# Sharing the one-hot gating of the gate-matrix expansion between VectorE and ScalarE, with a four-slot second one-hot buffer

A Trainium2 kernel in raw Bass, reviewed for correctness before it was run.

## The reference

~~~python
import math
import jax, jax.numpy as jnp
from jax import lax
import numpy as np
D_MODEL = 1024
BATCH = 1
SEQ = 128
DEPTH = 2
DEC_BATCH = 1
DEC_SEQ = 512
PAST_LEN = 128
GRID_W = 64
Q_BLOCK = 128
ROPE_THETA = 10000.0
DIFF_HEADS = 4
DIFF_HEAD_DIM = 64
DIFF_V_DIM = 2 * DIFF_HEAD_DIM
DIFF_QK_WIDTH = DIFF_HEADS * 2 * DIFF_HEAD_DIM
DIFF_WIDTH = DIFF_HEADS * DIFF_V_DIM
GQA_HEADS = 8
GQA_KV_HEADS = 2
GQA_HEAD_DIM = 64
GQA_GROUP = GQA_HEADS // GQA_KV_HEADS
GQA_WIDTH = GQA_HEADS * GQA_HEAD_DIM
GQA_KV_WIDTH = GQA_KV_HEADS * GQA_HEAD_DIM
FOURIER_GROUPS = 4
FOURIER_GROUP_DIM = 128
FOURIER_WIDTH = FOURIER_GROUPS * FOURIER_GROUP_DIM
N_BRANCH = 3
BRANCH_WIDTH = 512
IN_SIZES = (DIFF_QK_WIDTH, DIFF_QK_WIDTH, DIFF_WIDTH, GQA_WIDTH, GQA_KV_WIDTH, GQA_KV_WIDTH,
            FOURIER_WIDTH, N_BRANCH * D_MODEL)
IN_COLS = sum(IN_SIZES)
PEER_HEADS = 8
PEER_KEYS = 128
PEER_EXPERTS = PEER_KEYS * PEER_KEYS
PEER_QUERY_DIM = 128
PEER_HALF = PEER_QUERY_DIM // 2
PEER_TOPK = 16
PEER_CHUNK = 128
DEEPNORM_ALPHA = (2 * DEPTH) ** 0.25
DEEPNORM_BETA = (8 * DEPTH) ** -0.25
LN_EPS = 1e-6
kernel_name = 'hybrid_diffusion_prefix_trunk_step'
def layer_norm(x, g=None, b=None):
    xf = x.astype(jnp.float32)
    mu = jnp.mean(xf, -1, keepdims=True)
    xc = xf - mu
    y = xc * lax.rsqrt(jnp.mean(xc * xc, -1, keepdims=True) + LN_EPS)
    if g is not None:
        y = y * g.astype(jnp.float32) + b.astype(jnp.float32)
    return y.astype(x.dtype)
def rms_norm(x, g):
    xf = x.astype(jnp.float32)
    y = xf * lax.rsqrt(jnp.mean(xf * xf, -1, keepdims=True) + LN_EPS) * g.astype(jnp.float32)
    return y.astype(x.dtype)
def axial_rope(n_tokens, dim):
    n_rows = n_tokens // GRID_W
    row = jnp.repeat(jnp.arange(n_rows), GRID_W).astype(jnp.float32)
    col = jnp.tile(jnp.arange(GRID_W), n_rows).astype(jnp.float32)
    n_freq = dim // 4
    freqs = ROPE_THETA ** (-jnp.arange(n_freq, dtype=jnp.float32) / n_freq)
    ang = jnp.concatenate([row[:, None] * freqs, col[:, None] * freqs], -1)
    return jnp.cos(ang), jnp.sin(ang)
def apply_rope(x, cos, sin):
    xp = x.astype(jnp.float32).reshape(x.shape[:-1] + (x.shape[-1] // 2, 2))
    xe, xo = xp[..., 0], xp[..., 1]
    c, s = cos[None, :, None, :], sin[None, :, None, :]
    out = jnp.stack([xe * c - xo * s, xe * s + xo * c], -1).reshape(x.shape)
    return out.astype(x.dtype)
def sweep_query_blocks(block_fn, q):
    b, s = q.shape[0], q.shape[1]
    nb = s // Q_BLOCK
    qb = jnp.moveaxis(q.reshape((b, nb, Q_BLOCK) + q.shape[2:]), 1, 0)
    out = jnp.moveaxis(lax.map(block_fn, qb), 0, 1)
    return out.reshape((b, s) + out.shape[3:])
def diff_attention(q, k, v, lam):
    scale = DIFF_HEAD_DIM ** -0.5
    def block(qb):
        s = jnp.einsum('bqhmd,bkhmd->bhmqk', qb, k).astype(jnp.float32) * scale
        a = jax.nn.softmax(s, axis=-1)
        w = (a[:, :, 0] - lam * a[:, :, 1]).astype(v.dtype)
        return jnp.einsum('bhqk,bkhd->bqhd', w, v)
    return sweep_query_blocks(block, q)
def gqa_attention(q, k, v):
    scale = GQA_HEAD_DIM ** -0.5
    def block(qb):
        s = jnp.einsum('bqhgd,bkhd->bhgqk', qb, k).astype(jnp.float32) * scale
        a = jax.nn.softmax(s, axis=-1).astype(v.dtype)
        return jnp.einsum('bhgqk,bkhd->bqhgd', a, v)
    return sweep_query_blocks(block, q)
def fourier_mix(z):
    f = jnp.fft.fft2(z.astype(jnp.float32), axes=(1, 3), norm='ortho')
    return jnp.real(f).astype(z.dtype)
def token_mixer(h, lp, rope, ctx_kv):
    b, s, _ = h.shape
    z = h @ lp['w_in']
    splits = np.cumsum(IN_SIZES)[:-1].tolist()
    dq, dk, dv, gq, gk, gv, fz, gz = jnp.split(z, splits, axis=-1)
    dq = dq.reshape(b, s, DIFF_HEADS, 2, DIFF_HEAD_DIM)
    dk = dk.reshape(b, s, DIFF_HEADS, 2 * DIFF_HEAD_DIM)
    dv = dv.reshape(b, s, DIFF_HEADS, DIFF_V_DIM)
    gq = rms_norm(gq.reshape(b, s, GQA_KV_HEADS, GQA_GROUP, GQA_HEAD_DIM), lp['q_norm_g'])
    gk = rms_norm(gk.reshape(b, s, GQA_KV_HEADS, GQA_HEAD_DIM), lp['k_norm_g'])
    gv = gv.reshape(b, s, GQA_KV_HEADS, GQA_HEAD_DIM)
    own_kv = (dk, dv, gk, gv)
    dk_att = dk.reshape(b, s, DIFF_HEADS, 2, DIFF_HEAD_DIM)
    gk_att = gk
    if rope is not None:
        cos, sin = rope
        dq = apply_rope(dq.reshape(b, s, 2 * DIFF_HEADS, DIFF_HEAD_DIM), cos, sin).reshape(dq.shape)
        dk_att = apply_rope(dk_att.reshape(b, s, 2 * DIFF_HEADS, DIFF_HEAD_DIM), cos, sin).reshape(dk_att.shape)
        gq = apply_rope(gq.reshape(b, s, GQA_HEADS, GQA_HEAD_DIM), cos, sin).reshape(gq.shape)
        gk_att = apply_rope(gk, cos, sin)
    dv_att, gv_att = dv, gv
    if ctx_kv is not None:
        cdk, cdv, cgk, cgv = ctx_kv
        p = cdk.shape[1]
        dk_att = jnp.concatenate([dk_att, cdk.reshape(b, p, DIFF_HEADS, 2, DIFF_HEAD_DIM)], 1)
        dv_att = jnp.concatenate([dv_att, cdv], 1)
        gk_att = jnp.concatenate([gk_att, cgk], 1)
        gv_att = jnp.concatenate([gv_att, cgv], 1)
    lam_init = lp['lam_init']
    lam_vec = lp['diff_lam'].astype(jnp.float32)
    lam = (jnp.exp(jnp.sum(lam_vec[0] * lam_vec[1])) - jnp.exp(jnp.sum(lam_vec[2] * lam_vec[3]))
           + lam_init)
    d_o = diff_attention(dq, dk_att, dv_att, lam)
    d_o = (rms_norm(d_o, lp['diff_norm_g']) * (1.0 - lam_init)).reshape(b, s, DIFF_WIDTH)
    g_o = gqa_attention(gq, gk_att, gv_att).reshape(b, s, GQA_WIDTH)
    f_o = fourier_mix(fz.reshape(b, s, FOURIER_GROUPS, FOURIER_GROUP_DIM)).reshape(b, s, FOURIER_WIDTH)
    branches = jnp.stack([d_o, g_o, f_o], axis=2)
    y = jnp.einsum('bsnc,ncd->bsnd', branches, lp['w_branch'])
    gates = jax.nn.sigmoid(gz.reshape(b, s, N_BRANCH, D_MODEL))
    out = jnp.sum(gates * y, axis=2) @ lp['w_out']
    return out, own_kv
def peer_ffn(h, lp):
    b, s, d = h.shape
    t = b * s
    x = h.reshape(t, d)
    q = (x @ lp['peer_wq']).reshape(t, PEER_HEADS, 2, PEER_HALF)
    sc = jnp.einsum('thpd,hpnd->thpn', q, lp['peer_subkeys']).astype(jnp.float32)
    sv, si = lax.top_k(sc, PEER_TOPK)
    cand = (sv[:, :, 0, :, None] + sv[:, :, 1, None, :]).reshape(t, PEER_HEADS, PEER_TOPK * PEER_TOPK)
    cidx = (si[:, :, 0, :, None] * PEER_KEYS + si[:, :, 1, None, :]).reshape(t, PEER_HEADS, PEER_TOPK * PEER_TOPK)
    top_v, top_p = lax.top_k(cand, PEER_TOPK)
    experts = jnp.take_along_axis(cidx, top_p, axis=-1)
    gates = jax.nn.softmax(top_v, axis=-1).astype(h.dtype)
    u_tab, v_tab = lp['peer_u'], lp['peer_v']
    def chunk(args):
        xc, ec, gc = args
        act = jax.nn.gelu(jnp.einsum('cd,chkd->chk', xc, u_tab[ec]), approximate=False)
        return jnp.einsum('chk,chkd->cd', gc * act, v_tab[ec])
    n = t // PEER_CHUNK
    out = lax.map(chunk, (x.reshape(n, PEER_CHUNK, d),
                          experts.reshape(n, PEER_CHUNK, PEER_HEADS, PEER_TOPK),
                          gates.reshape(n, PEER_CHUNK, PEER_HEADS, PEER_TOPK)))
    return out.reshape(b, s, d)
def trunk_layer(x, mod, lp, rope, ctx_kv):
    sh1, sc1, g1, sh2, sc2, g2 = jnp.split(mod, 6, axis=-1)
    h = layer_norm(x) * (1.0 + sc1) + sh1
    mix, own_kv = token_mixer(h, lp, rope, ctx_kv)
    x = layer_norm(DEEPNORM_ALPHA * x + g1 * mix, lp['ln_g'][0], lp['ln_b'][0])
    h = layer_norm(x) * (1.0 + sc2) + sh2
    x = layer_norm(DEEPNORM_ALPHA * x + g2 * peer_ffn(h, lp), lp['ln_g'][1], lp['ln_b'][1])
    return x, own_kv
def setup_inputs(seed: int = 0) -> dict:
    key = jax.random.key(seed)
    ks = jax.random.split(key, 24)
    def nrm(k, shape, scale):
        return jax.random.normal(k, shape, jnp.float32) * scale
    d = D_MODEL
    return {
        'x_prompt': nrm(ks[0], (BATCH, SEQ, d), 1.0),
        'x_sample': nrm(ks[1], (DEC_BATCH, DEC_SEQ, d), 1.0),
        'cache_diff_k': nrm(ks[2], (DEC_BATCH, DEPTH, PAST_LEN, DIFF_HEADS, 2 * DIFF_HEAD_DIM), 1.0),
        'cache_diff_v': nrm(ks[3], (DEC_BATCH, DEPTH, PAST_LEN, DIFF_HEADS, DIFF_V_DIM), 1.0),
        'cache_gqa_k': nrm(ks[4], (DEC_BATCH, DEPTH, PAST_LEN, GQA_KV_HEADS, GQA_HEAD_DIM), 1.0),
        'cache_gqa_v': nrm(ks[5], (DEC_BATCH, DEPTH, PAST_LEN, GQA_KV_HEADS, GQA_HEAD_DIM), 1.0),
        'c': nrm(ks[6], (DEC_BATCH, d), 1.0),
        'c_ctx': nrm(ks[7], (d,), 1.0),
        'w_mod': nrm(ks[8], (DEPTH, d, 6 * d), 0.5 * d ** -0.5),
        'b_mod': nrm(ks[9], (DEPTH, 6 * d), 0.01),
        'w_in': nrm(ks[10], (DEPTH, d, IN_COLS), d ** -0.5),
        'diff_lam': nrm(ks[11], (DEPTH, 4, DIFF_HEAD_DIM), 0.1),
        'diff_norm_g': 1.0 + nrm(ks[12], (DEPTH, DIFF_V_DIM), 0.01),
        'q_norm_g': 1.0 + nrm(ks[13], (DEPTH, GQA_HEAD_DIM), 0.01),
        'k_norm_g': 1.0 + nrm(ks[14], (DEPTH, GQA_HEAD_DIM), 0.01),
        'w_branch': nrm(ks[15], (DEPTH, N_BRANCH, BRANCH_WIDTH, d), DEEPNORM_BETA * BRANCH_WIDTH ** -0.5),
        'w_out': nrm(ks[16], (DEPTH, d, d), DEEPNORM_BETA * d ** -0.5),
        'ln_g': 1.0 + nrm(ks[17], (DEPTH, 2, d), 0.01),
        'ln_b': nrm(ks[18], (DEPTH, 2, d), 0.01),
        'peer_wq': nrm(ks[19], (DEPTH, d, PEER_HEADS * PEER_QUERY_DIM), d ** -0.5),
        'peer_subkeys': nrm(ks[20], (DEPTH, PEER_HEADS, 2, PEER_KEYS, PEER_HALF), PEER_HALF ** -0.5),
        'peer_u': nrm(ks[21], (DEPTH, PEER_EXPERTS, d), d ** -0.5),
        'peer_v': nrm(ks[22], (DEPTH, PEER_EXPERTS, d), DEEPNORM_BETA),
    }
def reference(x_prompt, x_sample, cache_diff_k, cache_diff_v, cache_gqa_k, cache_gqa_v, c, c_ctx,
              w_mod, b_mod, w_in, diff_lam, diff_norm_g, q_norm_g, k_norm_g, w_branch, w_out,
              ln_g, ln_b, peer_wq, peer_subkeys, peer_u, peer_v):
    def layer_params(l):
        return {'w_in': w_in[l], 'diff_lam': diff_lam[l], 'diff_norm_g': diff_norm_g[l],
                'q_norm_g': q_norm_g[l], 'k_norm_g': k_norm_g[l], 'w_branch': w_branch[l],
                'w_out': w_out[l], 'ln_g': ln_g[l], 'ln_b': ln_b[l], 'peer_wq': peer_wq[l],
                'peer_subkeys': peer_subkeys[l], 'peer_u': peer_u[l], 'peer_v': peer_v[l],
                'lam_init': 0.8 - 0.6 * math.exp(-0.3 * l)}
    xp = x_prompt
    dk_list, dv_list, gk_list, gv_list = [], [], [], []
    for l in range(DEPTH):
        lp = layer_params(l)
        mod = (jax.nn.silu(c_ctx) @ w_mod[l] + b_mod[l])[None, None, :]
        xp, (dk, dv, gk, gv) = trunk_layer(xp, mod, lp, None, None)
        dk_list.append(dk); dv_list.append(dv); gk_list.append(gk); gv_list.append(gv)
    new_diff_k = jnp.stack(dk_list, axis=1)
    new_diff_v = jnp.stack(dv_list, axis=1)
    new_gqa_k = jnp.stack(gk_list, axis=1)
    new_gqa_v = jnp.stack(gv_list, axis=1)
    rope = axial_rope(x_sample.shape[1], DIFF_HEAD_DIM)
    xs = x_sample
    for l in range(DEPTH):
        lp = layer_params(l)
        mod = (jax.nn.silu(c) @ w_mod[l] + b_mod[l])[:, None, :]
        ctx_kv = (cache_diff_k[:, l], cache_diff_v[:, l], cache_gqa_k[:, l], cache_gqa_v[:, l])
        xs, _ = trunk_layer(xs, mod, lp, rope, ctx_kv)
    return (xp, xs, new_diff_k, new_diff_v, new_gqa_k, new_gqa_v)
_drawn_inputs = setup_inputs
def setup_inputs(seed=0):
    import zlib
    import numpy as np
    out = dict(_drawn_inputs(seed))
    spreads = {}
    factors = {'cache_diff_k': 7.599,
     'cache_diff_v': 7.265,
     'cache_gqa_k': 8.0,
     'cache_gqa_v': 8.0,
     'b_mod': 3.993,
     'diff_lam': 8.0,
     'diff_norm_g': 8.0,
     'q_norm_g': 8.0,
     'k_norm_g': 5.68}
    for name, (base, spread) in spreads.items():
        noise = np.random.default_rng([zlib.crc32(name.encode()), seed]).standard_normal(out[name].shape)
        drawn = base * np.exp(spread * noise) if base else spread * noise
        out[name] = __import__('jax').numpy.asarray(drawn.astype(out[name].dtype))
    for name, factor in factors.items():
        out[name] = (out[name] * factor).astype(out[name].dtype)
    return out
~~~

## The kernel before

This version passed the check below.

Parts that the change does not touch are left out, as marked.

~~~python
from contextlib import ExitStack
from dataclasses import dataclass
import concourse.bass as bass
from concourse import mybir
from concourse.alu_op_type import AluOpType as ALU
F32 = mybir.dt.float32
F32R = mybir.dt.float32r
U32 = mybir.dt.uint32
BF16 = mybir.dt.bfloat16
ACT = mybir.ActivationFunctionType
AX = mybir.AxisListType
P = 128
D = 1024
KC = D // P
LAYERS = 2
NT = 5
T = NT * P
TILES = ((0, 1), (2, 3, 4))
FIRST = (0, 2)
COLS = (2 * P, 3 * P)
HEADS = 8
TOPK = 16
KEYS = 128
ALPHA = float((2 * LAYERS) ** 0.25)
EPS = 1e-6
SCALE = 64.0 ** -0.5
LOWEST = -3.0e38
RING = 4
SLOT = 2048
MOD1, DFT = 0, 35
MODS_AFTER = (2, 2, 0, 2, 2, 0, 2, 2, 2, 2, 0)
COLUMNS_AFTER = {2: 2, 5: 3, 8: 4, 10: 5}
IN_SLOT = [8 + k + sum(MODS_AFTER[:k]) for k in range(11)]
MOD2_SLOT = [IN_SLOT[k] + 1 + n for k in range(11) for n in range(MODS_AFTER[k])]
assert sorted(IN_SLOT + MOD2_SLOT) == list(range(8, DFT)) and len(MOD2_SLOT) == 16
HALF = 3
MERGE_A, OUT_A = 37, 55
MERGE_B, WQA, MERGE_B2, OUT_B, SUB, WQB, WQC, PEER = 59, 62, 66, 81, 85, 86, 90, 94
NB = KEYS // 2
PER_LAYER = PEER + 2 * NB
# ... lines 41 to 46 left out
POSITION = [n % RING for n in range(MERGE_A)] \
# ... lines 48 to 50 left out
FILLS = [POSITION.count(p) for p in range(RING + 1)]
N_STD = 13
N_MOD = 24
N_COL = 6
N_HT = 15
N_HTV = 5
N_XT = 20
N_IN = 11
N_Z = 5 * N_IN
N_BLK = 4
N_TR = 18
N_F = 5
UNITS = 8
N_UNIT = NT * UNITS
PAIR_STEPS = N_UNIT // 2
TILE_PAIRS = UNITS // 2
N_T = 3 * TILE_PAIRS + 6 * (PAIR_STEPS - TILE_PAIRS)
N_BR = NT
N_MG = 48
N_OUT = 20
N_MHI = 32
N_MLO = 24
N_OLO = 8
N_MT = 2 * KC
N_Q = 12
NS = 2
ND = NT - NS
TD = ND * P
D0 = NS * P
QUADS = P // 4
N_QUAD = ND * QUADS
N_SPLIT = 2 * NB
PARAM_DMAS = 4
EXPERTS = KEYS * KEYS
RECTANGLES = ((0, 1, 16), (1, 2, 8), (3, 4, 4), (7, 9, 2))
PAIRS = sum(n * w for _, n, w in RECTANGLES)
# ... lines 87 to 89 left out
PHASES = 2 * NS
GB = 8
PER_TURN = 16
TURNS = P // PER_TURN
N_GATHER = PHASES * P
EARLY = 8
C_ID, C_IOTA, C_COS, C_SIN, C_NSIN, C_ROPEC, C_ROPES, C_ONE, C_LAM, C_BASE, C_SEL = 0, 128, 256, 384, 512, 640, 768, 896, 1024, 1028, 1030
NCONST = 1032
# ... lines 98 to 115 left out
def trunk(nc, weights, u_rows, v_rows, consts, x_in, cond, bcol, rows, lnrows, cache_k, cache_v, x_wait,
          y, new_dk, new_dv, new_gk, new_gv, gate_matrix):
    ctx = ExitStack()
    with ctx:
        def sem(name):
            return ctx.enter_context(nc.semaphore(name))
        slab_floats = 53200
        slab_at = -(-nc.sbuf_base // 32) * 32
        ctx.enter_context(nc.sbuf_tensor("slab", [P, slab_floats], F32))
# ... lines 125 to 201 left out
        mtmp, t = at("mtmp", [T], t)
        oall, _ = at("oall", [NT, 512], z_at)
        mT, t = of_group("mT", KC, k_at)
        sq_out, _ = at("sq_out", [2560], k_at + KC * COLS[0])
        brT, _ = of_group("brT", 8, q_at)
        diag, _ = at("diag", [2, KC, P], t)
        x_mix = x
        lnr, t = at("lnr", [2, D], t)
        otmp, t = at("otmp", [2, 256], t)
        assert t <= f_at
        mT_lo, _ = of_group("mT_lo", KC, k_at, F32R)
        brT_hi, _ = of_group("brT_hi", 8, q_at, F32R)
        fT_hi, _ = of_group("fT_hi", 4, f_at, F32R)
        mT_hi = [[h[g][:, c, :] for h in (brT_hi, fT_hi) for c in range(4)] for g in range(2)]
        gate1, _ = at("gate1", [2, D], tmp_at + 3840)
        mrow, _ = at("mrow", [1024], slab_floats - 1024)
        o = arena
        stg, o = at("stg", [2, NB, 2, 64], o)
        xn2, _ = at("xn2", [ND, D], arena)
        q2_at = o
        qT2, o = at("qT2", [8, T], o)
        oh_at = o
        ohA, _ = at("ohA", [4, 4, P], o)
        work, o = at("work", [16, P], o)
        ohB, _ = at("ohB", [2, 4, P], o)
        cand_at = o
        cand, o = at("cand", [8, 256], o)
        pairs, t = at("pairs", [HEADS, PAIRS], cand_at)
        whole, t = at("whole", [11, P], t, U32)
        assert t <= o
        score_at = o
        sif16, _ = at("sif16", [16, TOPK, TOPK], score_at, BF16)
        cand16, _ = at("cand16", [16, TOPK, TOPK], cand_at, BF16)
        o = score_at + 16 * P
        qcur2, _ = at("qcur2", [8, P], ring_at + POSITION[SUB] * SLOT + 1024)
        sv, o = at("sv", [16, TOPK], o)
        si, o = at("si", [16, TOPK], o, U32)
        sif, o = at("sif", [16, TOPK], o)
        pv, o = at("pv", [8, TOPK], o)
        pi, o = at("pi", [8, TOPK], o, U32)
        pif, _ = at("pif", [2, P], o, BF16)
        o = o + P
        idx, o = at("idx", [3, P], o)
        idxT, o = at("idxT", [3, P], o)
        pw, o = at("pw", [8, TOPK], o)
        pm, o = at("pm", [16], o)
        qT2_a, _ = at("qT2_a", [8, 2 * P], k_at)
        keys_a, _ = at("keys_a", [HEADS, P], f_at)
        work_a, _ = at("work_a", [16, P], q_at)
# ... lines 251 to 298 left out
        ident = const[:, C_ID:C_ID + P]
        iota = const[:, C_IOTA:C_IOTA + P]
        ropec = const[:, C_ROPEC:C_ROPEC + P].rearrange("p (t f) -> p t f", t=4)
        ropes = const[:, C_ROPES:C_ROPES + P].rearrange("p (t f) -> p t f", t=4)
        PS = ctx.enter_context(nc.psum_tensor("PS", [P, 8 * 512], F32))
# ... lines 304 to 359 left out
        mhi_ready = sem("mhi_ready")
        mlo_ready = sem("mlo_ready")
        olo_ready = sem("olo_ready")
        keys_full = sem("keys_full")
        mT_hi_ready = sem("mT_hi_ready")
        mT_lo_ready = sem("mT_lo_ready")
        mg_full = sem("mg_full")
        sg_ready = sem("sg_ready")
        mg_done = sem("mg_done")
        out_full = sem("out_full")
        out_done = sem("out_done")
        q_full = sem("q_full")
        q_ready = sem("q_ready")
        qcur2_ready = sem("qcur2_ready")
        sc_full = sem("sc_full")
        score_ready = sem("score_ready")
        best_ready = sem("best_ready")
        sif_ready = sem("sif_ready")
        sif16_ready = sem("sif16_ready")
        exp_ready = sem("exp_ready")
        idx_ready = sem("idx_ready")
        idxT_full = sem("idxT_full")
        idxT_ready = sem("idxT_ready")
        oh_ready = sem("oh_ready")
        quad_full = sem("quad_full")
        quad_ready = sem("quad_ready")
        tile_expanded = sem("tile_expanded")
        g_stored = [sem(f"g_stored{i}") for i in range(2)]
        g_early = sem("g_early")
        hhi_ready = sem("hhi_ready")
        hlo_ready = sem("hlo_ready")
        hi_ready = sem("hi_ready")
        split_ready = sem("split_ready")
        h_full = sem("h_full")
        gelu_ready = sem("gelu_ready")
        g_loaded = [sem(f"g_loaded{i}") for i in range(2)]
        weighed = sem("weighed")
        W_hi_ready = sem("W_hi_ready")
        W_ready = sem("W_ready")
        v_full = sem("v_full")
        acc_taken = sem("acc_taken")
        htok_full = sem("htok_full")
        htok_ready = sem("htok_ready")
        got_full = [sem(f"got_full{i}") for i in range(GB)]
        got_used = sem("got_used")
        sidx_ready = sem("sidx_ready")
        picked_ready = sem("picked_ready")
        picked_act = sem("picked_act")
        layer_done = sem("layer_done")
# ... lines 409 to 433 left out
        BRANCHES = (2, 0, 1)
# ... lines 435 to 448 left out
        def _(sp):
            def load(l, n):
                sp.dma_start(slot_at(n),
                             weights[bass.ds(l * PER_LAYER + n, 1)].rearrange("o p f -> (o p) f")
                             ).then_inc(slot_full[POSITION[n]], 16)
            with sp.Fori(0, LAYERS) as l:
                for n in range(PEER + RING):
                    if n < RING:
# ... lines 457 to 464 left out
                    if n == WQA:
                        sp.wait_ge(out_full, layer_at(l, N_OUT, 8))
                        sp.dma_start(keys_a[:, :, :].rearrange("p h n -> p (h n)"),
                                     weights[bass.ds(l * PER_LAYER + SUB, 1), :, 0:HEADS * P].rearrange("o p f -> (o p) f")
                                     ).then_inc(keys_full, 16)
                    load(l, n)
                def load_g(b, u):
                    sp.dma_start(G[:, u, :, :, :].rearrange("p g j t -> p (g j t)"),
                                 gate_matrix[bass.ds(b, 1)].rearrange("o p n -> (o p) n")
                                 ).then_inc(g_loaded[u], 16)
                sp.wait_ge(g_stored[0], layer_at(l, 16 * ND, 16 * ND))
# ... lines 476 to 480 left out
                load(l, PEER + RING)
                with sp.Fori(0, NB // 2 - 2) as i:
                    for u in range(4):
                        b2 = u // 2
# ... lines 485 to 488 left out
                        sp.dma_start(ring[:, (RING + 1 + u) % RING, :],
                                     weights[bass.ds(l * PER_LAYER + i * 4 + (PEER + RING + 1 + u), 1)]
                                     .rearrange("o p f -> (o p) f")
                                     ).then_inc(slot_full[(RING + 1 + u) % RING], 16)
# ... lines 493 to 571 left out
        def _(pe):
# ... lines 573 to 579 left out
            with pe.Fori(0, LAYERS) as l:
# ... lines 581 to 779 left out
                def gate_rows(w):
# ... lines 781 to 785 left out
                    for s in range(2):
                        for h in range(2):
                            last = mm(bank(4 + 2 * s + h), const[:, C_ONE:C_ONE + P], diag[:, s, 4 * h:4 * h + 4, :],
                                      start=True, stop=True)
                    last.then_inc(row_full, 1)
# ... lines 791 to 798 left out
                def merge(group, j):
                    pos, half, dc = j // 8, j % 8 // 4, j % 4
                    n = BRANCHES[pos]
                    slot = merge_slot(group, 6 * pos + 3 * half + 1)
                    wb = slot_at(slot).rearrange("p (c n) -> p c n", c=4)
                    g = j // 2
# ... lines 805 to 844 left out
                def score_tile(t):
# ... lines 846 to 848 left out
                    for h in range(HEADS):
                        for p in range(2):
                            r = slice(64 * p, 64 * p + 64)
                            last = mm(PS[:, 1024 * p + h * P:1024 * p + h * P + P], qcur2[r, h, :], keys[r, h, :],
                                      start=True, stop=True)
                    last.then_inc(sc_full, 1)
                def score_early(t):
                    if t:
                        pe.wait_ge(score_ready, layer_at(l, NT, t))
                    for h in range(HEADS):
                        for p in range(2):
                            r = slice(64 * p, 64 * p + 64)
                            last = mm(PS[:, 2048 + 1024 * p + h * P:2048 + 1024 * p + h * P + P],
                                      qT2_a[r, h, t * P:t * P + P], keys_a[r, h, :], start=True, stop=True)
                    last.then_inc(sc_full, 1)
# ... lines 864 to 903 left out
                    if j == 6:
                        score_early(1)
                    if j == 18:
                        tokens_first()
                project_out(1)
                pe.wait_ge(htok_ready, layer_at(l, 2 * NS, 2 * NS))
                ln_turn(1, xn2, [2], FIRST[1])
                pe.wait_ge(hT_ready, layer_at(l, N_HT, NT + 6))
                queries(WQB, 4, slice(2 * P, 3 * P))
                wait_slot(pe, l, SUB)
                score_tile(2)
                pe.wait_ge(q_ready, layer_at(l, N_Q, 8))
                ln_turn(1, xn2, [3, 4], FIRST[1])
                pe.wait_ge(hT_ready, layer_at(l, N_HT, N_HT))
                queries(WQC, 8, slice(3 * P, T))
                def expand_tile(t, final=False):
                    pe.wait_ge(idx_ready, l * ND + t + 1)
                    pe.wait_ge(q_ready, layer_at(l, N_Q, N_Q))
                    for n in range(3):
                        last = turn(bank(4, n * P, n * P + P), idx[:, n, :])
                    last.then_inc(idxT_full, 1)
                    if not final:
                        score_tile(t + (NS + 1))
                    def quad(i, u):
                        pe.wait_ge(oh_ready, l * N_QUAD + t * QUADS + i * 4 + (u + 1))
                        for k in range(4):
                            last = mm(bank(4 + u, k * P, k * P + P), ohA[:, u, k, :], ohB[:, u % 2, k, :],
                                      start=True, stop=True)
                        last.then_inc(quad_full, 1)
                    for u in range(4):
                        quad(0, u)
                    with pe.Fori(1, P // 16) as i:
                        for u in range(4):
                            pe.wait_ge(quad_ready, l * N_QUAD + t * QUADS + i * 4 + (u - 3))
                            quad(i, u)
                with pe.Fori(0, ND - 1) as t:
                    expand_tile(t)
                expand_tile(ND - 1, final=True)
                pe.wait_ge(quad_ready, layer_at(l, N_QUAD, N_QUAD))
                pe.wait_ge(hlo_ready, l + 1)
                def up(b, s, wait_gelu=True):
                    uh = ring_hi[s][:, :].rearrange("p (c j n) -> p c j n", c=KC, j=2)
                    ul = ring_lo[:, s, :].rearrange("p (c j n) -> p c j n", c=KC, j=2)
                    for j in range(2):
                        if wait_gelu:
                            pe.wait_ge(gelu_ready, l * (2 * NB) + b * 2 + (j - 1))
                        for c in range(KC):
                            last = three(bank(j, 0, TD), uh[:, c, j, :], ul[:, c, j, :],
                                         hT_hi[:, c, :], hT_lo[:, c, D0:T], c == 0, c == KC - 1)
                        last.then_inc(h_full, 1)
                def down(b, s, par, first=False, final=False):
# ... lines 955 to 975 left out
                down(1, 0, 1)
                with pe.Fori(1, NB // 2 - 1) as i:
                    split_wait(i * 4 + 1)
                    up(i * 2 + 1, 1)
# ... lines 980 to 992 left out
        def _(act):
            A = nc.scalar.activation
# ... lines 995 to 999 left out
            with act.Fori(0, LAYERS) as l:
# ... lines 1001 to 1003 left out
                def modulate(part, tiles):
                    for t in tiles:
                        s = 0 if t == 0 else 1
                        for h in range(1 if part == 0 else 2):
                            j = 10 * part + 2 * t + h
                            act.wait_ge(xT_full, layer_at(l, N_XT, j + 1))
                            for c in range(4):
                                k = 4 * h + c
                                q = 24 * part + k
                                last = A(hT[:, k, t * P:t * P + P], bank(4 + j % 4, c * P, c * P + P), ACT.Identity,
                                         bias=modc[:, q, s:s + 1], scale=modc[:, q + 8, s:s + 1])
                            last.then_inc(hT_ready, 1)
                def mod_rows(slots, n, src):
# ... lines 1017 to 1062 left out
                tr = [0]
                def qk_out(dst, n, scale=1.0):
                    j = tr[0]
                    act.wait_ge(tr_full, layer_at(l, N_TR, j + 1))
                    src = bank(4 + j % 2, 0, n * P)
                    if dst.ndim == 3:
                        src = src.rearrange("p (c n) -> p c n", c=n)
                    if scale == 1.0:
                        nc.scalar.copy(dst, src).then_inc(tr_ready, 1)
                    else:
                        nc.scalar.mul(dst, src, scale).then_inc(tr_ready, 1)
                    tr[0] += 1
                for k in range(3):
# ... lines 1076 to 1114 left out
                def exps(g):
# ... lines 1116 to 1119 left out
                    for m in range(2):
                        last = A(prob[:, g % 2, m, 0:w], PS[:, s0 + m * 640:s0 + m * 640 + w], ACT.Exp,
                                 bias=nbias[:, g % 2, m:m + 1], scale=-1.0, accum_out=rsum[:, g % 2, m:m + 1])
                    last.then_inc(p_ready, 1)
                def probs_out(g, m):
# ... lines 1125 to 1169 left out
                def restore(group):
                    for t in TILES[group]:
                        act.dma_start(x_mix[:, t, :], x_wait[bass.ds(l, 1), t].rearrange("o p d -> p (o d)")).then_inc(x_back[t], 16)
                    merged_hi(group, 7)
                    for g in (14, 15):
# ... lines 1175 to 1181 left out
                def expand_indices(t, b):
                    act.wait_ge(sif_ready, l * NT + t + 1)
                    nc.scalar.copy(b.sif16[:, :, :, :], b.sif[:, :, :].unsqueeze(3).broadcast_to([P, 16, TOPK, TOPK])
                                   ).then_inc(sif16_ready, 1)
                def exp_best(t, b):
# ... lines 1187 to 1238 left out
                queries_out(qT2[:, :, 2 * P:3 * P], 4, P)
                act.drain()
                def query_tile(t):
                    act.wait_ge(sc_full, l * NT + t)
                    cols = slice(t * P, t * P + P) if isinstance(t, int) else bass.ds(t * P, P)
                    nc.scalar.copy(qcur2[:, :, :], qT2[:, :, cols]).then_inc(qcur2_ready, 1)
                def split_hi(s, n):
                    act.wait_ge(slot_full[s], 16 * (l * FILLS[s] + n + (POSITION[:PEER].count(s) + 1)))
                    nc.scalar.copy(ring_hi[s][:, :], ring[:, s, :]).then_inc(hi_ready, 1)
                def expand_tile(t, first=False, final=False):
                    if not final:
                        query_tile(t + (NS + 1))
                    expand_indices(t + NS, set_b)
                    exp_best(t + NS, set_b)
                    act.wait_ge(idxT_full, l * ND + t + 1)
                    nc.scalar.copy(idxT[:, :, :].rearrange("p a n -> p (a n)"), bank(4, 0, 3 * P)).then_inc(idxT_ready, 1)
                    for half in range(2):
                        if final and half == 1:
                            nc.scalar.copy(hT_hi[:, :, :], hT[:, :, D0:T]).then_inc(hhi_ready, 1)
                            split_hi(0, 0)
                            split_hi(1, 0)
                        if not first:
                            act.wait_ge(g_stored[half], 16 * (l * ND + t))
                        st = stg[:, half, :, :, :].rearrange("p b j t -> p (b j) t")
                        with act.Fori(0, 4) as i:
                            for u in range(4):
                                act.wait_ge(quad_full, l * N_QUAD + t * QUADS + i * 4 + (16 * half + u + 1))
                                nc.scalar.copy(st[:, :, bass.ds(i * 16 + 4 * u, 4)],
                                               bank(4 + u).rearrange("p (t j) -> p j t", t=4)).then_inc(quad_ready, 1)
                        act.wait_ge(quad_ready, l * N_QUAD + t * QUADS + 16 * (half + 1))
                        parts = ((0, EARLY), (EARLY, NB)) if final and half == 1 else ((0, NB),)
                        for b0, b1 in parts:
                            act.dma_start(
                                gate_matrix.rearrange("b p (g n) -> p b g n", g=2 * ND)[:, b0:b1, bass.ds(t * 2 + half, 1), :]
                                .rearrange("p b g n -> p b (g n)"),
                                stg[:, half, b0:b1, :, :].rearrange("p b j t -> p b (j t)")
                                ).then_inc(g_early if b1 == EARLY else g_stored[half], 16)
                    nc.scalar.copy(used, const[:, 0:1]).then_inc(tile_expanded, 1)
                wait_slot(act, l, SUB)
                query_tile(NS)
                modulate(1, [3, 4])
                queries_out(qT2[:, :, 3 * P:T], 8, 2 * P)
                act.drain()
                expand_tile(0, first=True)
                with act.Fori(1, ND - 1) as t:
                    expand_tile(t)
                expand_tile(ND - 1, final=True)
                act.wait_ge(quad_ready, layer_at(l, N_QUAD, N_QUAD))
                def gelu(b, buf_wait=True):
                    for j in range(2):
                        act.wait_ge(h_full, l * (2 * NB) + b * 2 + (j + 1))
                        if buf_wait and j == 0:
                            act.wait_ge(weighed, l * NB + b)
# ... lines 1292 to 1313 left out
                for phase in range(PHASES):
                    first, final = phase * TURNS, phase * TURNS + TURNS
                    with act.Fori(max(first, 1), min(final, NB // 2 - 1)) as i:
                        for u in range(2):
                            block_of(i, u)
# ... lines 1319 to 1327 left out
        def _(dve):
            tt, ts_, copy = nc.vector.tensor_tensor, nc.vector.tensor_scalar, nc.vector.tensor_copy
            stt = nc.vector.scalar_tensor_tensor
            reduce = nc.vector.tensor_reduce
            nc.vector.memset(cnds[:, :, :], 0.0).then_inc(cond_clear, 1)
            dve.wait_ge(setup, 48)
            copy(steps[:, :, :], iota[:, 0:TOPK].unsqueeze(2).broadcast_to([P, TOPK, TOPK]))
            for _ in range(2):
                nc.vector.memset(lamw[:, 10:11], 0.0).then_inc(ring_free, 1)
# ... lines 1337 to 1340 left out
            with dve.Fori(0, LAYERS) as l:
# ... lines 1342 to 1348 left out
                def aggregate(tiles=range(NT)):
# ... lines 1350 to 1353 left out
                    dve.drain()
                    ts_(var[:, a:e], mv[:, a:e, 1], EPS, None, ALU.add).then_inc(var_ready, 1)
                def inverse_root(k, tiles=range(NT)):
                    a, e = tiles[0], tiles[-1] + 1
# ... lines 1358 to 1364 left out
                def normalise(t, dst):
                    return ts_(dst, x[:, t, :], mv[:, t, 0:1], rstd[:, t:t + 1], ALU.subtract, ALU.mult)
                def post_norm(src, rows_sb, tiles):
                    for t in tiles:
# ... lines 1369 to 1383 left out
                tt(lamw[:, 4:5], lamw[:, 2:3], lamw[:, 3:4], ALU.subtract)
                copy(lamw[:, 6:7], const[:, bass.ds(l * 2 + (C_LAM + 1), 1)])
                dve.drain()
                tt(lamw[:, 4:5], lamw[:, 4:5], const[:, bass.ds(l * 2 + C_LAM, 1)], ALU.add)
                dve.drain()
                ts_(lamw[:, 5:6], lamw[:, 4:5], -1.0, None, ALU.mult)
                dve.wait_ge(col_full, layer_at(l, N_COL, 2))
                cols = PS[:, 0:64].rearrange("p (q s) -> p q s", s=2)
                tt(modc[:, 0:8, :], cols[:, 0:8, :], bc[:, 0:8].unsqueeze(2).broadcast_to([P, 8, 2]), ALU.add)
                stt(modc[:, 8:16, :], cols[:, 8:16, :], 1.0, bc[:, 8:16].unsqueeze(2).broadcast_to([P, 8, 2]),
                    ALU.add, ALU.add).then_inc(mod_ready, 1)
                dve.drain()
                for t in range(NT):
                    dve.wait_ge(xT_full, layer_at(l, N_XT, 2 * t + 2))
                    for c in range(4):
                        k = 4 + c
                        s = 0 if t == 0 else 1
                        last = ts_(hT[:, k, t * P:t * P + P], bank(4 + (2 * t + 1) % 4, c * P, c * P + P),
                                   modc[:, k + 8, s:s + 1], modc[:, k, s:s + 1], ALU.mult, ALU.add)
                    last.then_inc(hT_vector, 1)
# ... lines 1404 to 1407 left out
                def rotary(v, heads):
                    e = v.rearrange("p t h (f two) -> p t h f two", two=2)
                    xe, xo = e[:, :, :, :, 0], e[:, :, :, :, 1]
                    c = ropec.unsqueeze(2).broadcast_to([P, 4, heads, 32])
                    s = ropes.unsqueeze(2).broadcast_to([P, 4, heads, 32])
                    r = [rot[:, n, 0:4 * heads * 32].rearrange("p (t h f) -> p t h f", t=4, h=heads) for n in range(4)]
# ... lines 1414 to 1422 left out
                def mod_add(n):
                    dve.wait_ge(col_full, layer_at(l, N_COL, n + 1))
                    tt(modc[:, 8 * n:8 * n + 8, :], bank(6, 0, 16).rearrange("p (q s) -> p q s", s=2),
                       bc[:, 8 * n:8 * n + 8].unsqueeze(2).broadcast_to([P, 8, 2]), ALU.add).then_inc(modc_ready, 1)
                dve.wait_ge(z_ready, layer_at(l, N_Z, 15))
                mod_add(2)
                for v, n0, n in ((gq, 0, 40), (gk, 40, 10)):
# ... lines 1430 to 1433 left out
                    dve.drain()
                ts_(var[:, 0:50], var[:, 0:50], 1.0 / 64, EPS, ALU.mult, ALU.add).then_inc(var_ready, 1)
                root_wait(1)
                nc.vector.reciprocal(rstd[:, 0:50], std[:, 0:50])
# ... lines 1438 to 1466 left out
                def weights_of(g):
# ... lines 1468 to 1472 left out
                    if g % 2:
                        for m in range(2):
                            ts_(prob[:, 1, m, 0:w], prob[:, 1, m, 0:w], rinv[:, q, m:m + 1], None, ALU.mult).then_inc(w_ready, 1)
                        return
                    b = g // 2 % 2
# ... lines 1478 to 1505 left out
                dve.drain()
                ts_(modc[:, 32:40, :], modc[:, 32:40, :], 1.0, None, ALU.add).then_inc(mod_ready, 1)
                dv4 = oall[:, :, :].rearrange("p t (h d) -> p t h d", d=P)
                s4 = sq_out[:, :].rearrange("p (t h d) -> p t h d", t=NT, h=4)
# ... lines 1510 to 1565 left out
                dve.drain()
                ts_(var[:, 0:20], var[:, 0:20], 1.0 / P, EPS, ALU.mult, ALU.add).then_inc(var_ready, 1)
                gated(0, 1)
                root_wait(2)
# ... lines 1570 to 1601 left out
                def best_eight(t, b, scores):
# ... lines 1603 to 1606 left out
                    dve.drain()
                def found_eight(b, scores, half):
                    if half == 0:
                        nc.vector.memset(b.pm[:, :], 0.0)
# ... lines 1611 to 1625 left out
                def pair_sums(b):
                    at_pair = 0
                    for i0, n, w in RECTANGLES:
                        tt(b.pairs[:, :, at_pair:at_pair + n * w].rearrange("p h (i j) -> p h i j", i=n),
                           b.sv[:, 0:8, i0:i0 + n].unsqueeze(3).broadcast_to([P, 8, n, w]),
                           b.sv[:, 8:16, 0:w].unsqueeze(2).broadcast_to([P, 8, n, w]), ALU.add)
                        at_pair += n * w
                    nc.vector.memset(b.whole[:, 9, :], 7)
# ... lines 1634 to 1652 left out
                def places(b):
                    g0, g, s3, r, q1, q, below, mask, j, c7, c15 = (b.whole[:, n, :] for n in range(11))
                    copy(b.pm[:, 8:16], b.pv[:, :, 0])
                    dve.drain()
                    tt(b.pv[:, :, :], b.pv[:, :, :], b.pm[:, 8:16].unsqueeze(2).broadcast_to([P, 8, TOPK]),
                       ALU.subtract).then_inc(best_ready, 1)
                    flat = b.pi[:, :, :].rearrange("p h k -> p (h k)")
                    ts_(g0, flat, 4, None, ALU.logical_shift_right)
                    dve.drain()
                    ts_(g, g0, 3, None, ALU.min)
                    dve.drain()
                    ts_(s3, g, 3, None, ALU.bitwise_xor)
                    stt(r, g, -16.0, flat, ALU.mult, ALU.add)
                    tt(mask, c15, g, ALU.logical_shift_right)
# ... lines 1667 to 1670 left out
                    dve.drain()
                    ts_(q, q1, 1, None, ALU.logical_shift_right)
                    copy(b.pif[:, 1, :], j)
                    dve.drain()
                    tt(b.pif[:, 0, :], q, below, ALU.add)
                    dve.drain()
                def looked_up(t, b):
                    spots = b.pif[:, :, :].rearrange("p a (h k) -> p (a h) k", k=TOPK)
                    c = b.cand16
                    tt(c[:, :, :, :], steps[:, :, :].unsqueeze(1).broadcast_to([P, 16, TOPK, TOPK]),
                       spots.unsqueeze(2).broadcast_to([P, 16, TOPK, TOPK]), ALU.is_equal)
                    dve.drain()
                    dve.wait_ge(sif16_ready, l * NT + t + 1)
                    tt(c[:, :, :, :], c[:, :, :, :], b.sif16[:, :, :, :], ALU.mult)
                    dve.drain()
                def chosen(t, b, gates):
# ... lines 1687 to 1697 left out
                    return tt(gates.rearrange("p (h k) -> p h k", h=8), b.pw[:, :, :],
                              b.pm[:, 8:16].unsqueeze(2).broadcast_to([P, 8, TOPK]), ALU.mult)
                def listed(t):
                    chosen(t, set_a, sgate[:, t, :])
                    ts_(idx_a[:, 0, :], idx_a[:, 0, :], float(KEYS), const[:, bass.ds(l + C_BASE, 1)], ALU.mult, ALU.add)
                    dve.drain()
                    tt(sidx[:, t, :], idx_a[:, 0, :], idx_a[:, 1, :], ALU.add).then_inc(sidx_ready, 1)
# ... lines 1705 to 1741 left out
                        listed(j // 23)
                merged_lo(1, 6)
                merged_lo(1, 7)
                for j in range(12):
                    mixed_in(1, j)
                    if j == 10:
                        renormed(2, 7)
                        aggregate([2])
                    if j == 11:
                        inverse_root(9, [2])
                        normalise(2, xn2[:, 0, :]).then_inc(xn_ready, 1)
                        renormed(3, 8)
                renormed(4, 10)
                others = (3, 4)
                aggregate(others)
                inverse_root(11, others)
                for t in others:
                    normalise(t, xn2[:, t - FIRST[1], :]).then_inc(xn_ready, 1)
                with dve.Fori(0, ND) as t:
                    pick(t + NS, idx[:, 2, :], l * ND + t + 1).then_inc(idx_ready, 1)
                    dve.wait_ge(idxT_ready, l * ND + t + 1)
                    def onehots(i, u):
                        key = idxT[:, 0, bass.ds(i * 16 + 4 * u, 4)].unsqueeze(2).broadcast_to([P, 4, P])
                        tt(ohA[:, u, :, :], iota.unsqueeze(1).broadcast_to([P, 4, P]), key, ALU.is_equal)
                        for k in range(4):
                            token = bass.ds(i * 16 + (4 * u + k), 1)
                            last = ts_(ohB[:, u % 2, k, :], iota, idxT[:, 1, token], idxT[:, 2, token], ALU.is_equal, ALU.mult)
                        last.then_inc(oh_ready, 1)
                    for u in range(4):
                        if u >= 2:
                            dve.wait_ge(quad_full, l * N_QUAD + t * QUADS + (u - 1))
                        onehots(0, u)
                    with dve.Fori(1, P // 16) as i:
                        for u in range(4):
                            dve.wait_ge(quad_full, l * N_QUAD + t * QUADS + i * 4 + (u - 1))
                            onehots(i, u)
                dve.wait_ge(hhi_ready, l + 1)
                tt(hT_lo[:, :, D0:T], hT[:, :, D0:T], hT_hi[:, :, :].bitcast(F32), ALU.subtract).then_inc(hlo_ready, 1)
                def split_lo(s, n):
                    dve.wait_ge(hi_ready, l * N_SPLIT + n + 1)
                    tt(ring_lo[:, s, :], ring[:, s, :], ring_hi[s][:, :].bitcast(F32), ALU.subtract).then_inc(split_ready, 1)
                sums = [acc[:, 0, :].rearrange("p (c n) -> p c n", c=KC), acc[:, 1, :].rearrange("p (c n) -> p c n", c=KC),
                        spare[:, :].rearrange("p (c n) -> p c n", c=KC), hT[:, :, 0:P]]
                def weigh(b, u, turn):
                    dve.drain()
                    dve.wait_ge(g_loaded[u], 16 * (l * (NB // 2) + turn + 1))
                    dve.wait_ge(gelu_ready, l * (2 * NB) + b * 2 + 2)
                    tt(wtmp[:, :, :].rearrange("p j (g t) -> p j g t", t=64),
                       act_g[:, :, :].rearrange("p j (g t) -> p j g t", t=64),
                       G[:, u, :, :, :].rearrange("p g j t -> p j g t"), ALU.mult).then_inc(weighed, 1)
                def weight_lo(b, u):
                    dve.wait_ge(W_hi_ready, l * NB + b + 1)
                    tt(W_lo[:, u, :, :], wtmp[:, :, :], W_hi[:, u, :, :].bitcast(F32), ALU.subtract).then_inc(W_ready, 1)
                def rows_of(phase, turn, c):
                    s = phase // 2
                    if phase % 2 and c in (0, 6, 14):
                        dve.drain()
                    dve.wait_ge(got_full[c % GB], 16 * (l * (N_GATHER // GB) + turn * (PER_TURN // GB) + (c // GB + 1)))
                    b3 = got[c % GB].rearrange("p (c n) -> p c n", c=KC)
# ... lines 1801 to 1806 left out
                def two_blocks(phase, i, final=False):
                    if phase % 2:
                        copy(weight16[:, :], weight[:, bass.ds((i - phase * TURNS) * PER_TURN, PER_TURN)])
                    for u in range(2):
                        b = i * 2 + u
# ... lines 1812 to 1826 left out
                    if phase % 2 == 0:
                        dve.drain()
                        copy(picked[:, bass.ds((i - phase * TURNS) * PER_TURN, PER_TURN)], pick16[:, :])
                    dve.drain()
                def mix_row(t):
# ... lines 1832 to 1844 left out
                for phase in range(PHASES):
                    first, final = phase * TURNS, phase * TURNS + TURNS
                    with dve.Fori(first, min(final, NB // 2 - 1)) as i:
                        two_blocks(phase, i)
                    if phase == PHASES - 1:
# ... lines 1850 to 1880 left out
def constants(np):
# ... lines 1882 to 1896 left out
    parts = [np.eye(P), np.tile(n, (P, 1)), cos, sin, -sin, rc, rs, np.ones((P, P)), np.tile(lam, (P, 1)),
             np.tile(base, (P, 1)), np.tile(sel, (4, 1))]
# ... lines 1899 to 1939 left out
def build(nc):
    def dram(name, shape, kind):
        return nc.dram_tensor(name, shape, F32, kind=kind).ap()
# ... lines 1943 to 1987 left out
~~~

## The change

In the expansion of the PEER gates, VectorE built four gated one-hot columns per quad with four separate small instructions, and its run-ahead was limited by a two-slot `ohB`. The change builds three of the four columns as plain one-hots in a single `tensor_tensor` and lets ScalarE scale them in place by the per-slot gate, two quads ahead of its own PSUM evacuation. `ohB` grows to four slots so that it follows the `ohA` ring. A new semaphore, `gated_ready`, tells TensorE that a quad is complete.

~~~diff
--- before.py
+++ after.py
@@ -222,9 +222,9 @@
         qT2, o = at("qT2", [8, T], o)
         oh_at = o
         ohA, _ = at("ohA", [4, 4, P], o)
         work, o = at("work", [16, P], o)
-        ohB, _ = at("ohB", [2, 4, P], o)
+        ohB, _ = at("ohB", [4, 4, P], o)
         cand_at = o
         cand, o = at("cand", [8, 256], o)
         pairs, t = at("pairs", [HEADS, PAIRS], cand_at)
         whole, t = at("whole", [11, P], t, U32)
@@ -380,8 +380,9 @@
         idx_ready = sem("idx_ready")
         idxT_full = sem("idxT_full")
         idxT_ready = sem("idxT_ready")
         oh_ready = sem("oh_ready")
+        gated_ready = sem("gated_ready")
         quad_full = sem("quad_full")
         quad_ready = sem("quad_ready")
         tile_expanded = sem("tile_expanded")
         g_stored = [sem(f"g_stored{i}") for i in range(2)]
@@ -924,11 +925,11 @@
                     last.then_inc(idxT_full, 1)
                     if not final:
                         score_tile(t + (NS + 1))
                     def quad(i, u):
-                        pe.wait_ge(oh_ready, l * N_QUAD + t * QUADS + i * 4 + (u + 1))
+                        pe.wait_ge(gated_ready, l * N_QUAD + t * QUADS + i * 4 + (u + 1))
                         for k in range(4):
-                            last = mm(bank(4 + u, k * P, k * P + P), ohA[:, u, k, :], ohB[:, u % 2, k, :],
+                            last = mm(bank(4 + u, k * P, k * P + P), ohA[:, u, k, :], ohB[:, u, k, :],
                                       start=True, stop=True)
                         last.then_inc(quad_full, 1)
                     for u in range(4):
                         quad(0, u)
@@ -1259,13 +1260,31 @@
                             split_hi(1, 0)
                         if not first:
                             act.wait_ge(g_stored[half], 16 * (l * ND + t))
                         st = stg[:, half, :, :, :].rearrange("p b j t -> p (b j) t")
-                        with act.Fori(0, 4) as i:
+                        def gate_quad(i, q):
+                            act.wait_ge(oh_ready, l * N_QUAD + t * QUADS + i * 4 + (q + 1))
+                            for k in range(1, 4):
+                                token = bass.ds(i * 16 + (4 * q + k), 1)
+                                o = ohB[:, q % 4, k, :]
+                                last = A(o, o, ACT.Identity, scale=idxT[:, 2, token])
+                            last.then_inc(gated_ready, 1)
+                        def quad_out(i, u):
+                            act.wait_ge(quad_full, l * N_QUAD + t * QUADS + i * 4 + (16 * half + u + 1))
+                            nc.scalar.copy(st[:, :, bass.ds(i * 16 + 4 * u, 4)],
+                                           bank(4 + u).rearrange("p (t j) -> p j t", t=4)).then_inc(quad_ready, 1)
+                        if half == 0:
+                            gate_quad(0, 0)
+                            gate_quad(0, 1)
+                        with act.Fori(0, 4 - half) as i:
                             for u in range(4):
-                                act.wait_ge(quad_full, l * N_QUAD + t * QUADS + i * 4 + (16 * half + u + 1))
-                                nc.scalar.copy(st[:, :, bass.ds(i * 16 + 4 * u, 4)],
-                                               bank(4 + u).rearrange("p (t j) -> p j t", t=4)).then_inc(quad_ready, 1)
+                                gate_quad(i, 16 * half + u + 2)
+                                quad_out(i, u)
+                        if half:
+                            for u in range(4):
+                                if u < 2:
+                                    gate_quad(3, 16 + u + 2)
+                                quad_out(3, u)
                         act.wait_ge(quad_ready, l * N_QUAD + t * QUADS + 16 * (half + 1))
                         parts = ((0, EARLY), (EARLY, NB)) if final and half == 1 else ((0, NB),)
                         for b0, b1 in parts:
                             act.dma_start(
@@ -1762,19 +1781,18 @@
                     dve.wait_ge(idxT_ready, l * ND + t + 1)
                     def onehots(i, u):
                         key = idxT[:, 0, bass.ds(i * 16 + 4 * u, 4)].unsqueeze(2).broadcast_to([P, 4, P])
                         tt(ohA[:, u, :, :], iota.unsqueeze(1).broadcast_to([P, 4, P]), key, ALU.is_equal)
-                        for k in range(4):
-                            token = bass.ds(i * 16 + (4 * u + k), 1)
-                            last = ts_(ohB[:, u % 2, k, :], iota, idxT[:, 1, token], idxT[:, 2, token], ALU.is_equal, ALU.mult)
-                        last.then_inc(oh_ready, 1)
+                        others = idxT[:, 1, bass.ds(i * 16 + (4 * u + 1), 3)].unsqueeze(2).broadcast_to([P, 3, P])
+                        tt(ohB[:, u, 1:4, :], iota.unsqueeze(1).broadcast_to([P, 3, P]), others, ALU.is_equal)
+                        token = bass.ds(i * 16 + 4 * u, 1)
+                        ts_(ohB[:, u, 0, :], iota, idxT[:, 1, token], idxT[:, 2, token], ALU.is_equal, ALU.mult
+                            ).then_inc(oh_ready, 1)
                     for u in range(4):
-                        if u >= 2:
-                            dve.wait_ge(quad_full, l * N_QUAD + t * QUADS + (u - 1))
                         onehots(0, u)
                     with dve.Fori(1, P // 16) as i:
                         for u in range(4):
-                            dve.wait_ge(quad_full, l * N_QUAD + t * QUADS + i * 4 + (u - 1))
+                            dve.wait_ge(quad_full, l * N_QUAD + t * QUADS + i * 4 + (u - 3))
                             onehots(i, u)
                 dve.wait_ge(hhi_ready, l + 1)
                 tt(hT_lo[:, :, D0:T], hT[:, :, D0:T], hT_hi[:, :, :].bitcast(F32), ALU.subtract).then_inc(hlo_ready, 1)
                 def split_lo(s, n):
~~~

## The check

The check is the build for the chip, then a run in the instruction-level simulator with its race detector on. The run must end, and the outputs must be finite and agree with the reference within bounds. The ways it can end:

A. it passes
B. a data race: two accesses to the same memory (SBUF, PSUM or DRAM) that nothing orders, a PSUM bank conflict among them
C. a semaphore race: a wait that different increments can meet, or an increment or clear that is not ordered with a wait and can change what the wait sees
D. deadlock or hang: instructions wait on each other for ever, whether the build finds the cycle, the simulator stops, or the run times out
E. NaN or inf turns up in an output or on the way
F. wrong values: finite, but they differ from the reference by more than the check allows
G. a read of memory that was never written or still holds another tile's data, or an access out of bounds
H. the build refuses the kernel: no space, an operand or instruction that the hardware rules do not allow, or a check of the builder such as low-precision accumulation
I. the chip stops the program with an error

## The review, before the run

**Counts.** `QUADS` is 32.
- In half 0, ScalarE gates quads 0 and 1. Then `Fori(0, 4)` gates `i*4 + u + 2`, quads 2 to 17, and evacuates 0 to 15.
- In half 1, `Fori(0, 3)` gates 18 to 29 and evacuates 16 to 27. The tail gates 30 and 31 and evacuates 28 to 31.
- That makes 32 increments of `gated_ready` per tile, in order. They match TensorE's `l * N_QUAD + t * QUADS + i * 4 + (u + 1)`.
- `ohB[:, q % 4]` is the right slot, because `i*4` does not change the residue.
- The largest token is 48 + 4·19 + 3 = 127. The VectorE slice of three ends at 112 + 13 + 3 = 128. Both are in bounds.

**Deadlock.**
- Before evacuating quad q, ScalarE needs the one-hots of q+2. VectorE builds those once quads 0 to q−2 are multiplied.
- TensorE's quad q−2 needs its gating and the evacuation of q−6. Both are already behind ScalarE.
- At the tile start, gating 0 and 1 needs only `idxT_ready`, which ScalarE has just raised.
- In the final tile ScalarE pauses for `hT_hi` and two `split_hi` calls with quads 16 and 17 already gated. Those slot waits already had to be met with the expansion stalled.

**`ohB` ring.**
- VectorE rewrites slot u after `quad_full ... (u - 3)`, so quad q−4 has been read. TensorE read it only after `gated_ready`, so ScalarE's in-place write is also ordered before.
- The first four quads have no wait of their own. They follow `idxT_ready` of this tile, which ScalarE raises after evacuating the whole previous tile.
- `ohA` keeps four slots. TensorE now reaches it through `oh_ready`, then ScalarE, then `gated_ready`.

**`idxT` as scale.** ScalarE writes `idxT` and later reads it as a pointer scale, a same-engine read after write. The path `idxT_ready` → VectorE → `oh_ready` → ScalarE closes it with semaphores. The next tile's copy of `idxT` is ordered through the quads and `idxT_full`.

**PSUM.** `quad(0, 0)` writes bank 4 after ScalarE's copy of the transposes, because the gating comes later in ScalarE's program. Evacuation and `quad_ready` are unchanged.

**Numerics and coverage.** Column 0 is still gated on VectorE. Columns 1 to 3 are gated once each, and every element is written before TensorE reads it. The Trainium skill's "ScalarE: Activation LUTs" gives ACTIVATE as `func(scale * in + bias)`, so Identity on 0 or 1 with zero bias returns the gate or zero. The dynamic `scale` is a `[P, 1]` float32 operand, like the dynamic scalars VectorE already uses.

**Aliasing, the least trusted place.** `ohB` grows from 1024 to 2048 floats and now covers all of `cand`, so it also covers `pairs`, `whole` and `cand16`.
- It ends exactly at `score_at`, so `sif16` is not touched.
- Within a tile, `pick` finishes with this region before `idx_ready`, which precedes the one-hots.
- In the next tile, `pick` writes `work`, under all of `ohA`, before `pairs`. The wait that protects `ohA` is not shown, but it must cover quads 28 to 31, the same instructions that read `ohB`. It therefore covers the shallower in-loop wait too.
- The remaining exposure is a buffer placed on the second half of `cand` and written before the final tile's quads end. Candidates are `hT_hi`, `ring_hi[0]`, `ring_hi[1]`, `hT_lo` or a gather buffer. Their placement is not shown. `hT_hi` plus one `ring_hi` slot is 3072 + 2048 = 5120 floats, exactly the dead `qT2`, and another slot fits exactly at `score_at`. A clean placement is therefore likely but not proven.

**Build.** There is one more semaphore and the slab top does not move. The local names `o` and `others` stay inside nested functions.

Chances: A 75%, B 11%, C 1%, D 3%, E 1%, F 3%, G 1%, H 4%, I 1%.

Forecast: A

## The result

The version passed the check. It also gave the right result on a Trainium2 chip.

## Which parts matter

Each of these was run through the same check:

- the change without its part at lines 928 to 930 (from `pe.wait_ge(oh_ready, l * N_QUAD + t * QUADS + i * 4 + (u + 1))`) of the kernel before: failed with a data race ("RaceCondition: Single-core race (core 0) / READ(ohB_123) without proper synchronization with prior op WRITE(ohB_123) which is Activation instruction #511, but this READ is only synchronized with Activation instructions through #510. / Prior Instruction I-14323 : ACT Activation wait:S[oh_ready]>=R[Activation_tmp_14320] out=[dt.float32@ohB_123_set+128:[[2048, 128], [1, 128]]] in=[dt.float32@ohB_123_set+128:[[2048, 128], [1, 128]], 0, dt.float32@idxT_137_set+257:[[384, 128], [1, 1]], 0] func=ActivationFunctionType.Identity ")
- the change without its part at lines 1263 to 1267 (from `with act.Fori(0, 4) as i:`) of the kernel before: deadlocked ("DeadlockException: Deadlock detected! / simulate(): machine quiescent with 21 timeline(s) still parked — deadlock: /   core 0 I-11662: parked on DeviceAcquire { device: Engine { engine: PE, component: WAIT_STAGE }, role: OTHER, parts: DeviceParts { mask: 65535, mode: 0 } }")
- the change without its part at lines 1766 to 1772 (from `for k in range(4):`) of the kernel before: read memory that it had not written, or went out of bounds ("RuntimeError: Attempt to read data for sbuf tensor ohB_123 (id: 81) accessed memory that's potentially conflicting with /   - cand16_128 (line 130, ")

## Why

**The new hand-off.** Each quad now passes through three engines. VectorE raises `oh_ready` on its last one-hot instruction, and ScalarE scales columns 1 to 3 in place and raises `gated_ready` on the last of them. TensorE waits with `pe.wait_ge(gated_ready, ...)`.

The run without the TensorE part decides this place. With the old `oh_ready` wait (and the old `u % 2` index, which gives quads 0 and 1 the same slots as before the removal), the detector reported a `READ(ohB_123)` unordered with an Activation write. The write it names has output offset 128 (slot 0, k = 1) and scale offset 257 (2·128 + 1, token 1). That is the first instruction of `gate_quad(0, 0)`.

**Counts.** Per tile ScalarE gates 2 quads before the loop, 16 in half 0, 12 in the half-1 loop and 2 in the tail. The total is 32, which equals `QUADS`.

The run without the ScalarE part keeps TensorE's new wait but has no increment of `gated_ready`. In code order TensorE stops at `quad(0, 0)`, and ScalarE at its first evacuation, on `quad_full`. VectorE can go no further than `onehots(1, 0)`, whose wait also needs the first `quad_full`. No engine holds an increment that could release TensorE. The tool reported 21 parked timelines and names a PE wait stage; the semaphore is read from the code.

**Lead of two.** Before evacuating quad q, ScalarE needs the one-hots of q+2. VectorE builds them once quad q−2 is multiplied, and that needs quad q−6 evacuated, which is already done. By this count a lead of eight would close a cycle (not run).

The tail's `if u < 2` matters as well. The `oh_ready` counts of quads 32 and 33 belong to one-hots of the next tile, which need an `idxT_ready` that ScalarE raises only later, and the tokens of these quads, 129 to 131 and 133 to 135, are out of bounds, past the last, 127 (not run).

**The four-slot ring.** The wait for quad n is `quad_full` ≥ n−3, so quad n−4, the last user of slot n mod 4, has been read. One less would let VectorE overwrite a slot still to be read (not run). The first four quads of a tile follow `idxT_ready`, and ScalarE raises it after evacuating the whole previous tile.

**Memory under the larger `ohB`.** It starts at `cand_at`, and its 2048 floats now cover all of `cand` and `cand16`.

The run without the VectorE part shows that this overlap is real. VectorE then fills only slots 0 and 1 (`u % 2`). ScalarE's `gate_quad(0, 2)` reads in slot 2, which starts at `cand_at` + 1024, and the simulator refused a read of `ohB_123` that conflicts with `cand16_128`. The message does not name the reading engine; the code makes ScalarE the first reader of that slot.

In the full change the three-column `tensor_tensor` and the single gated column write all four columns of slot u before `oh_ready`.

**Values.** Columns 1 to 3 hold 0 or 1 and are scaled once by `idxT[:, 2, token]`. Column 0 is gated on VectorE only. The Trainium skill's page "ScalarE: Activation LUTs" gives the operation as `func(scale * in + bias)`.

**Not settled by shown lines.** At the end of a tile VectorE has waited only through quad 27, where it used to wait through quad 29. Some other wait must hold the next tile's writes over `cand` until quads 28 to 31 are read. `tile_expanded`, raised at the end of each tile, is a candidate, but its waiter is left out. So is the placement of the final tile's `hT_hi`, `ring_hi` and `hT_lo`. The clean full run found no conflict among these accesses; it does not say which wait or which placement prevents one.

## On a chip

The change was also run on a Trainium2 chip and gave the right result, so that question is answered for that run. Whether the move to ScalarE saves time is shown by nothing here. One hazard that the chip could have exposed is closed in the code: ScalarE reads `idxT` as a scale only after the round trip through `idxT_ready` and `oh_ready`, and does not rely on same-engine order.

## The review in hindsight

The forecast was right. Two steps decided it. One was the count of 32 `gated_ready` increments per tile together with the lead of two against a ring of four. The other was the remark that TensorE now reaches `ohA` "through `oh_ready`, then ScalarE, then `gated_ready`". The runs with TensorE's or ScalarE's part left out fail along exactly this chain.

The review named aliasing as the least trusted place. The run without VectorE's part confirms the overlap with `cand16`, though there it failed through a slot that VectorE had not filled and not through missing order. Its argument for the next tile holds if `pick`, whose lines are left out, writes `work` before `pairs` as the review says: the version before passed, so whatever held `work` off `ohA` had to cover quads 30 and 31, and therefore 28 and 29.

One step was weak. The "likely" clean placement of `hT_hi` and `ring_hi` rests on sizes that happen to fit, not on a line. The review did mark it "not proven".

## What to carry to other kernels

When an in-place stage on another engine is put between a producer and a consumer, move the consumer's wait to the new stage's semaphore, check that the new stage itself waits for everything of the producer's that the consumer reads, and count the new increments over every loop, prologue and tail. If the consumer still waits on the producer alone it races with the in-place write; if the new stage makes no increments the pipeline stops. When a ring is deepened, change every engine's slot index together, and check what shares the new bytes: a slot that the producer does not fill can still hold the data of whatever shares its bytes.
